# A change to a kernel

A Trainium2 kernel in Tile for eight cores. Each change is traced through the code before it is run; then its result is given, and at the end why.

## The reference

~~~python
import jax, jax.numpy as jnp
from jax import lax
import numpy as np
D_MODEL = 1024
BATCH = 1
SEQ = 1024
DEPTH = 1
CHUNK = 64
Q_BLOCK = 128
SB_HEADS = 8
SB_HEAD_DIM = 64
SB_WIDTH = SB_HEADS * SB_HEAD_DIM
HG_HEADS = 4
HG_HEAD_DIM = 128
HG_WIDTH = HG_HEADS * HG_HEAD_DIM
N_BRANCH = 2
D_FF = 4 * D_MODEL
IN_COLS = 3 * SB_WIDTH + 4 * HG_WIDTH + N_BRANCH * D_MODEL
EPS = 1e-6
kernel_name = "hybrid_stickbreak_hgrn2_gated_merge"
def rmsnorm(x, g):
    xf = x.astype(jnp.float32)
    y = xf * lax.rsqrt(jnp.mean(xf * xf, axis=-1, keepdims=True) + EPS)
    return y * g.astype(jnp.float32)
def split_heads(t, n_heads):
    b, s, w = t.shape
    return t.reshape(b, s, n_heads, w // n_heads).transpose(0, 2, 1, 3)
def merge_heads(t):
    b, h, s, d = t.shape
    return t.transpose(0, 2, 1, 3).reshape(b, s, h * d)
def stick_breaking_attention(q, k, v):
    b, h, s, dh = q.shape
    nb = s // Q_BLOCK
    scale = dh ** -0.5
    qb = q.reshape(b, h, nb, Q_BLOCK, dh).transpose(2, 0, 1, 3, 4)
    kpos = jnp.arange(s)
    def block(args):
        qi, i = args
        qpos = i * Q_BLOCK + jnp.arange(Q_BLOCK)
        z = jnp.einsum('bhqd,bhkd->bhqk', qi, k) * scale
        mask = kpos[None, :] < qpos[:, None]
        log_beta = jax.nn.log_sigmoid(z)
        log_rem = jnp.where(mask, log_beta - z, 0.0)
        between = lax.cumsum(log_rem, axis=3, reverse=True) - log_rem
        w = jnp.where(mask, jnp.exp(log_beta + between), 0.0)
        return jnp.einsum('bhqk,bhkd->bhqd', w, v)
    out = lax.map(block, (qb, jnp.arange(nb)))
    return out.transpose(1, 2, 0, 3, 4).reshape(b, h, s, dh)
def hgrn2_chunkwise(q, k, v, log_f):
    b, h, s, dk = q.shape
    dv = v.shape[-1]
    nc = s // CHUNK
    def to_chunks(t):
        return t.reshape(b, h, nc, CHUNK, t.shape[-1]).transpose(2, 0, 1, 3, 4)
    qc, kc, vc, gc = to_chunks(q), to_chunks(k), to_chunks(v), to_chunks(log_f)
    causal = jnp.arange(CHUNK)[:, None] >= jnp.arange(CHUNK)[None, :]
    def step(state, inp):
        qi, ki, vi, gi = inp
        bcum = jnp.cumsum(gi, axis=2)
        diff = bcum[:, :, :, None, :] - bcum[:, :, None, :, :]
        decay = jnp.exp(jnp.where(causal[:, :, None], diff, -jnp.inf))
        scores = jnp.einsum('bhtd,bhsd,bhtsd->bhts', qi, ki, decay)
        o = jnp.einsum('bhts,bhse->bhte', scores, vi) \
            + jnp.einsum('bhtd,bhde->bhte', qi * jnp.exp(bcum), state)
        b_last = bcum[:, :, -1:, :]
        k_dec = ki * jnp.exp(b_last - bcum)
        state = jnp.exp(b_last[:, :, 0, :])[..., None] * state \
            + jnp.einsum('bhsd,bhse->bhde', k_dec, vi)
        return state, o
    s0 = jnp.zeros((b, h, dk, dv), jnp.float32)
    _, o = lax.scan(step, s0, (qc, kc, vc, gc))
    return o.transpose(1, 2, 0, 3, 4).reshape(b, h, s, dv)
def hybrid_layer(x, layer, norm1_g, w_in, b_gate, lb_logits, hg_norm_g, w_o_sb, w_o_hg, w_out,
                 norm2_g, w_ff1, w_ff2):
    f32 = jnp.float32
    xn = rmsnorm(x, norm1_g[layer])
    u = xn @ w_in[layer].astype(f32)
    c = np.cumsum([SB_WIDTH, SB_WIDTH, SB_WIDTH, HG_WIDTH, HG_WIDTH, HG_WIDTH, HG_WIDTH, D_MODEL])
    q_sb, k_sb, v_sb, f_raw, i_hg, q_hg, g_hg, gate_sb, gate_hg = jnp.split(u, list(c), axis=-1)
    o_sb = stick_breaking_attention(split_heads(q_sb, SB_HEADS), split_heads(k_sb, SB_HEADS),
                                    split_heads(v_sb, SB_HEADS))
    o_sb = merge_heads(o_sb)
    lb_all = jnp.cumsum(jax.nn.softmax(lb_logits.astype(f32), axis=0), axis=0)
    lb = lb_all[layer]
    sig = jax.nn.sigmoid(f_raw)
    f = lb + (1.0 - lb) * sig
    log_f = jnp.log(f)
    k_hg = (1.0 - lb) * jax.nn.sigmoid(-f_raw)
    o_hg = hgrn2_chunkwise(split_heads(jax.nn.silu(q_hg), HG_HEADS), split_heads(k_hg, HG_HEADS),
                           split_heads(i_hg, HG_HEADS), split_heads(log_f, HG_HEADS))
    o_hg = rmsnorm(o_hg, hg_norm_g[layer].reshape(HG_HEADS, 1, HG_HEAD_DIM))
    o_hg = merge_heads(o_hg) * jax.nn.silu(g_hg)
    bg = b_gate[layer].astype(f32)
    g_a = jax.nn.sigmoid(gate_sb + bg[:D_MODEL])
    g_b = jax.nn.sigmoid(gate_hg + bg[D_MODEL:])
    merged = g_a * (o_sb @ w_o_sb[layer].astype(f32)) + g_b * (o_hg @ w_o_hg[layer].astype(f32))
    h = x.astype(f32) + merged @ w_out[layer].astype(f32)
    hn = rmsnorm(h, norm2_g[layer])
    a = jnp.square(jax.nn.relu(hn @ w_ff1[layer].astype(f32)))
    h = h + a @ w_ff2[layer].astype(f32)
    return h
def setup_float32(seed: int = 0) -> dict:
    key = jax.random.key(0)
    ks = jax.random.split(key, 14)
    f32 = jnp.float32
    def nrm(k, shape, fan_in):
        return jax.random.normal(k, shape, f32) * (fan_in ** -0.5)
    return {
        "x": jax.random.normal(ks[0], (BATCH, SEQ, D_MODEL), f32),
        "norm1_g": 1.0 + 0.05 * jax.random.normal(ks[1], (DEPTH, D_MODEL), f32),
        "w_in": nrm(ks[2], (DEPTH, D_MODEL, IN_COLS), D_MODEL),
        "b_gate": 0.05 * jax.random.normal(ks[3], (DEPTH, N_BRANCH * D_MODEL), f32),
        "lb_logits": 0.5 * jax.random.normal(ks[4], (DEPTH + 1, HG_WIDTH), f32),
        "hg_norm_g": 1.0 + 0.05 * jax.random.normal(ks[5], (DEPTH, HG_WIDTH), f32),
        "w_o_sb": nrm(ks[6], (DEPTH, SB_WIDTH, D_MODEL), SB_WIDTH),
        "w_o_hg": nrm(ks[7], (DEPTH, HG_WIDTH, D_MODEL), HG_WIDTH),
        "w_out": nrm(ks[8], (DEPTH, D_MODEL, D_MODEL), D_MODEL),
        "norm2_g": 1.0 + 0.05 * jax.random.normal(ks[9], (DEPTH, D_MODEL), f32),
        "w_ff1": nrm(ks[10], (DEPTH, D_MODEL, D_FF), D_MODEL),
        "w_ff2": nrm(ks[11], (DEPTH, D_FF, D_MODEL), D_FF),
        "final_g": 1.0 + 0.05 * jax.random.normal(ks[12], (D_MODEL,), f32),
    }
def reference_float32(x, norm1_g, w_in, b_gate, lb_logits, hg_norm_g, w_o_sb, w_o_hg, w_out,
              norm2_g, w_ff1, w_ff2, final_g):
    h = x.astype(jnp.float32)
    for layer in range(DEPTH):
        h = hybrid_layer(h, layer, norm1_g, w_in, b_gate, lb_logits, hg_norm_g, w_o_sb, w_o_hg,
                         w_out, norm2_g, w_ff1, w_ff2)
    return rmsnorm(h, final_g).astype(x.dtype)
_drawn_inputs = setup_float32
def setup_float32(seed=0):
    import zlib
    import numpy as np
    out = dict(_drawn_inputs(seed))
    spreads = {}
    factors = {'b_gate': 6.422, 'lb_logits': 2.921, 'hg_norm_g': 3.533}
    for name, (base, spread) in spreads.items():
        noise = np.random.default_rng([zlib.crc32(name.encode()), seed]).standard_normal(out[name].shape)
        drawn = base * np.exp(spread * noise) if base else spread * noise
        out[name] = __import__('jax').numpy.asarray(drawn.astype(out[name].dtype))
    for name, factor in factors.items():
        out[name] = (out[name] * factor).astype(out[name].dtype)
    return out
def setup_inputs():
    return {k: jnp.asarray(v).astype(jnp.bfloat16) for k, v in setup_float32(0).items()}
def reference(**inputs):
    out = reference_float32(**{k: v.astype(jnp.float32) for k, v in inputs.items()})
    return jax.tree.map(lambda v: v.astype(jnp.bfloat16), out)
~~~

## The kernel

This version passes the check below. Parts that the changes do not touch are left out, as marked.

~~~python
from concourse import mybir
import concourse.bass as bass
from concourse.libnrt import get_dma_mask_from_physical, logical_to_physical_core_id
from concourse.replica_groups import CoreAddress
from concourse.masks import make_identity, make_upper_triangular, make_lower_triangular
BF = mybir.dt.bfloat16
F = mybir.dt.float32
AF = mybir.ActivationFunctionType
ALU = mybir.AluOpType
EPS = 1e-6
GROUPS = [list(range(8))]
NEG = -30000.0
CLAMP = 80.0
NW1 = 17
NW2 = 18
PRE = 8
MID = 14
XA = 640
BIG = 1.0e30
def input_shard_spec():
    return {"x": (None, ("core_a", "core_b", "hbm"), None)}
class Buf:
    def __init__(self, cls, make):
        self.cls, self.make, self.tile, self.users = cls, make, None, 0
    def get(self):
        if self.tile is None:
            self.tile = self.make()
        return self.tile
class Plan:
    ENGS = ("PE", "ACT", "DVE", "POOL", "NET")
    LAT = {"PE": 0.2, "ACT": 0.14, "DVE": 0.12, "POOL": 0.15, "NET": 0.0}
    def __init__(self, caps):
        self.ops, self.writer, self.caps = [], {}, dict(caps)
    def op(self, eng, dur, fn, reads=(), writes=(), bufs=(), hold=()):
        deps = {self.writer[n] for n in list(reads) + list(writes) if n in self.writer}
        i = len(self.ops)
        engs = (eng,) if isinstance(eng, str) else eng
        durs = dur if isinstance(dur, tuple) else (dur,) * len(engs)
        self.ops.append(dict(engs=engs, durs=durs, fn=fn, deps=deps, bufs=list(bufs)))
        for b in list(bufs) + list(hold):
            b.users += 1
        for n in writes:
            self.writer[n] = i
        return i
    def emit(self, order):
        assert sorted(i for i, _ in order) == list(range(len(self.ops)))
        done = set()
        for i, e in order:
            o = self.ops[i]
            assert o["deps"] <= done and self.ENGS[e] in o["engs"]
            done.add(i)
            if o["fn"] is not None:
                o["fn"](self.ENGS[e])
def kernel(tc, ins, outs):
    nc = tc.nc
    out = outs[0]
    x = ins["x"]
    w_in = ins["w_in"][0]
    pid = nc.partition_id()
    half = pid % 2
    hp = (pid // 2) * 2
    hd = pid // 2
    def sync_dep(later, earlier):
        tc.add_manual_dep(later.ins, earlier.ins.name, mybir.DependencyInfo(mybir.DependencyClass.Sync, mybir.DependencyReason.DATA), reason="pace")
    def order_dep(later, earlier):
        tc.add_manual_dep(later.ins, earlier.ins.name, mybir.DependencyInfo(mybir.DependencyClass.NoSync, mybir.DependencyReason.DATA), reason="order")
    import contextlib
    es = contextlib.ExitStack()
    per = es.enter_context(tc.sbuf_pool(name="per", bufs=1))
    psum = es.enter_context(tc.psum_pool(name="psum", bufs=1))
    def mm_bank(dt=F, n=512):
        return psum.tile([128, n], dt, tag="mm", bufs=2, name="mmb")
    def z_bank():
        return psum.tile([128, 512], F, tag="z", bufs=4, name="zb")
    W1 = per.tile([128, 8, 4096], BF, tag="W1", name="W1")
    WOS = per.tile([128, 4, 1024], BF, tag="WOS", name="WOS")
    WOH = per.tile([128, 4, 1024], BF, tag="WOH", name="WOH")
    WOUT = per.tile([128, 8, 1024], BF, name="WOUT")
    ident = per.tile([128, 128], BF, name="ident")
    ones = per.tile([128, 128], BF, name="ones")
    prmT = per.tile([128, 40], F, name="prmT")
    xT = per.tile([128, 8, 128], BF, name="xT")
    gT_all = per.tile([128, 8, 2, 128], BF, name="gT_all")
    oR = per.tile([128, 2, 4, 128], BF, name="oR")
    epst = per.tile([128, 1], F, name="epst")
    ph1 = tc.sbuf_pool(name="ph1", bufs=1)
    p1 = ph1.__enter__()
    apool = tc.sbuf_pool(name="att", bufs=1)
    ap = apool.__enter__()
    earlyA = tc.sbuf_pool(name="earlyA", bufs=1, side="right")
    pa = earlyA.__enter__()
    xnT = pa.tile([128, 8, 8, 128], BF, name="xnT")
    orecv = per.tile([128, 2, 8, 128], BF, name="orecv")
    st_all = per.tile([128, 8, 128], BF, name="st_all")
    ccm = tc.collective(replica_groups=GROUPS, shared_outs=[xnT[:], gT_all[:], orecv[:], st_all[:]], sems=8)
    cc = ccm.__enter__()
    nc.scalar.preload_act_table_set("natural_log_exp_and_others")
    whi = pa.tile([128, 8, 128], BF, name="whi")
    wsb = pa.tile([128, 8, 192], BF, name="wsb")
    wg = pa.tile([128, 8, 256], BF, name="wg")
    prm = pa.tile([24, 128], BF, name="prm")
    prm2 = pa.tile([16, 128], BF, name="prm2")
    wh = [pa.tile([128, 8, 128], BF, name="wh%d" % n) for n in range(3)] + [whi]
    earlyX = tc.sbuf_pool(name="earlyX", bufs=1, side="right")
    px = earlyX.__enter__()
    xo = px.tile([128, 1024], BF, name="xo")
    nc.sync.dma_start(out=xo[:, 0:XA], in_=x[0][:, 0:XA])
    nc.scalar.dma_start(out=xo[:, XA:1024], in_=x[0][:, XA:1024])
    nc.scalar.dma_start(out=WOS[:, 0, 0:512], in_=ins["w_o_sb"][0][0:128, 0:512])
    nc.scalar.dma_start(out=prm[0:8, :], in_=ins["norm1_g"][0].rearrange("(a b) -> a b", b=128))
    nc.scalar.dma_start(out=prm[8:16, :], in_=ins["norm2_g"][0].rearrange("(a b) -> a b", b=128))
    wv3 = w_in.rearrange("(c p) f -> p c f", p=128)
    def load_wh(n):
        off = (1536, 2560, 3072, 2048)[n]
        return nc.sync.dma_start(out=wh[n][:], in_=wv3[:, :, bass.ds(hd * 128 + off, 128)])
    def load_sb(n):
        return nc.sync.dma_start(out=wsb[:, :, n * 64:(n + 1) * 64], in_=wv3[:, :, bass.ds(pid * 64 + n * 512, 64)])
    for n in range(3):
        load_sb(n)
    load_wh(0)
    nc.vector.memset(prm2[:], 0.0)
    nc.sync.dma_start(out=prm2[0:2, :], in_=ins["lb_logits"][:, bass.ds(hd * 128, 128)])
    nc.sync.dma_start(out=prm2[2:4, :], in_=ins["b_gate"][0, bass.ds(pid * 256, 256)].rearrange("(a b) -> a b", b=128))
    nc.sync.dma_start(out=prm2[4:5, :], in_=ins["hg_norm_g"][0:1, bass.ds(hd * 128, 128)])
    nc.vector.memset(ones[:], 1.0)
    make_identity(nc, ident[:])
    nc.gpsimd.dma_start(out=prm[16:24, :], in_=ins["final_g"].rearrange("(a b) -> a b", b=128))
    nc.vector.memset(epst[:], EPS)
    wb = z_bank()
    def warm(n, after=None):
        for _ in range(n):
            m_ = nc.tensor.matmul(wb[:, 0:128], lhsT=ones[:], rhs=ones[:], start=True, stop=True, skip_group_check=True)
            if after is not None:
                order_dep(m_, after)
        return m_
    w_ = warm(26)
    pp = mm_bank(BF, 1024)
    order_dep(nc.tensor.transpose(pp[:, 0:24], prm[:], ident[0:24, 0:24]), w_)
    nc.scalar.copy(prmT[:, 0:24], pp[:, 0:24])
    g1T = prmT[:, 0:8]
    g2T = prmT[:, 8:16]
    xnm = px.tile([128, 8, 128], BF, name="xnm")
    ss = p1.tile([128, 2], F, name="ss")
    xnv = xnm[:].rearrange("p c f -> p (c f)")
    nc.scalar.activation(xnv[:, 0:XA], xo[:, 0:XA], AF.Square, accum_out=ss[:, 0:1])
    nc.vector.tensor_tensor_reduce(xnv[:, XA:1024], xo[:, XA:1024], xo[:, XA:1024], 1.0 / 1024, EPS, ALU.mult, ALU.add, ss[:, 1:2])
    rs = p1.tile([128, 1], F, name="rs")
    nc.scalar.activation(rs[:], ss[:, 0:1], AF.Ln, scale=1.0 / 1024, bias=ss[:, 1:2])
    nc.scalar.activation(rs[:], rs[:], AF.Exp, scale=-0.5)
    xn = px.tile([128, 1024], BF, name="xn")
    pts = [psum.tile([128, 1024], BF, tag="z", bufs=4, name="pt") for _ in range(2)]
    for n, (a, b) in enumerate(((0, 2), (2, 8))):
        nc.vector.tensor_scalar(xn[:, a * 128:b * 128], xo[:, a * 128:b * 128], rs[:], None, op0=ALU.mult)
        for c in range(a, b):
            t_ = nc.tensor.transpose(pts[n][:, c * 128:(c + 1) * 128], xn[:, c * 128:(c + 1) * 128], ident[:])
    for q in range(4):
        cs = slice(q * 2, q * 2 + 2)
        ev = nc.vector.tensor_tensor(xnm[:, cs, :], pts[min(q, 1)][:].rearrange("p (c f) -> p c f", f=128)[:, cs, :],
                                g1T[:, cs].unsqueeze(2).to_broadcast([128, 2, 128]), op=ALU.mult)
        inc = cc.remote_dma_broadcast_einops(xnT[:, cs, :, :], xnm[:, cs, :], remote_sem=cc.sems[q], repeat="R p c f -> S p c R f")
    pt2 = mm_bank(BF, 1024)
    for c in range(8):
        m_ = nc.tensor.transpose(pt2[:, c * 128:(c + 1) * 128], xo[:, c * 128:(c + 1) * 128], ident[:])
        order_dep(m_, t_)
    nc.scalar.copy(xT[:].rearrange("p c f -> p (c f)"), pt2[:])
    w_ = warm(24, m_)
    loads = [load_wh(1), load_wh(3), load_wh(2)]
    sync_dep(loads[0], ev)
    loads.append(nc.sync.dma_start(out=wg[:], in_=wv3[:, :, bass.ds(pid * 256 + 3584, 256)]))
    lbd = p1.tile([128, 1], F, name="lbd")
    for q in range(4):
        cc.wait_inc(cc.sems[q], inc, acquire=[xnT[:, q * 2:q * 2 + 2, :, :]])
    earlyX.__exit__(None, None, None)
    earlyB = tc.sbuf_pool(name="earlyB", bufs=1, side="right", reuse_waits="tile")
    wp = earlyB.__enter__()
    ut = p1.tile([128, 128], BF, name="ut")
    make_upper_triangular(nc, ut[:], val=1.0, diag=False)
    negtri = p1.tile([128, 128], BF, name="negtri")
    make_lower_triangular(nc, negtri[:], val=-1.0, diag=True)
    negm = p1.tile([128, 128], BF, name="negm")
    make_lower_triangular(nc, negm[:], val=NEG, diag=True)
    negones = p1.tile([128, 128], BF, name="negones")
    nc.vector.memset(negones[:], -1.0)
    mb = p1.tile([128, 128], BF, name="mb")
    nc.gpsimd.memset(mb[:], 1.0)
    mb3 = mb[:].rearrange("p (n w) -> p n w", w=8)
    nc.gpsimd.affine_select(out=mb3, in_=mb3, pattern=[[-8, 16], [0, 8]], compare_op=ALU.is_ge, fill=0.0, base=0, channel_multiplier=1)
    nc.gpsimd.affine_select(out=mb3, in_=mb3, pattern=[[8, 16], [1, 8]], compare_op=ALU.is_ge, fill=0.0, base=0, channel_multiplier=-1)
    m8 = p1.tile([128, 128], BF, name="m8")
    nc.gpsimd.memset(m8[:], 0.0)
    m83 = m8[:].rearrange("p (n w) -> p n w", w=16)
    nc.gpsimd.memset(m83[:, :, 8:16], 1.0)
    nc.gpsimd.affine_select(out=m83, in_=m83, pattern=[[-16, 8], [0, 16]], compare_op=ALU.is_ge, fill=0.0, base=0, channel_multiplier=1)
    nc.gpsimd.affine_select(out=m83, in_=m83, pattern=[[16, 8], [0, 16]], compare_op=ALU.is_ge, fill=0.0, base=7, channel_multiplier=-1)
    par = p1.tile([128, 8], F, name="par")
    nc.gpsimd.memset(par[:], 0.0)
    nc.gpsimd.memset(par[:].rearrange("p (a b) -> p a b", b=2)[:, :, 1:2], 1.0)
    flO = p1.tile([128, 1], F, name="flO")
    nc.vector.tensor_copy(flO[:], par[:, bass.ds(pid, 1)])
    flE = p1.tile([128, 1], F, name="flE")
    nc.vector.tensor_scalar(flE[:], flO[:], -1.0, 1.0, op0=ALU.mult, op1=ALU.add)
    def load(dst, src, depth=4):
        d = nc.sync.dma_start(out=dst, in_=src)
        sync_dep(d, loads[-depth])
        loads.append(d)
    def stream(dst, src, piece):
        n = dst.shape[1]
        for a in range(0, n, piece):
            load(dst[:, a:a + piece, :], src[a * 128:(a + piece) * 128, :].rearrange("(a p) f -> p a f", p=128))
    load(WOS[:, 0, 512:1024], ins["w_o_sb"][0][0:128, 512:1024])
    stream(WOS[:, 1:4], ins["w_o_sb"][0][128:512], 1)
    stream(WOH, ins["w_o_hg"][0], 1)
    stream(WOUT, ins["w_out"][0], 1)
    def load_w1(i):
        a, hh = divmod(i, 4)
        load(W1[:, a, hh * 1024:(hh + 1) * 1024], ins["w_ff1"][0, a * 128:(a + 1) * 128, hh * 1024:(hh + 1) * 1024])
    for i in range(NW1):
        load_w1(i)
    xnf = xnT[:].rearrange("p c a f -> p c (a f)")
    QT = p1.tile([128, 1024], BF, name="QT")
    KT = p1.tile([128, 1024], BF, name="KT")
    order_dep(nc.vector.memset(KT[64:128, :], 0.0), ev)
    xo_off = bass.ds(half * 4, 4)
    osend = p1.tile([128, 2, 8, 128], BF, name="osend")
    order_dep(nc.vector.memset(osend[:, 0], 0.0), ev)
    incs, exps, last_pv = {}, [None], [None]
    Sz = [[p1.tile([128, 512], BF, name="Sx%d%d" % (g, j)) for j in range(2)] for g in range(2)]
# ... lines 228 to 230 left out
    gsend = p1.tile([128, 2, 8, 128], BF, name="gsend")
    vp = p1.tile([128, 8, 128], BF, name="vp")
    kT = p1.tile([128, 512], BF, name="kT")
    qT = p1.tile([128, 512], BF, name="qT")
    ggT = p1.tile([128, 512], BF, name="ggT")
    iv = p1.tile([128, 4, 128], BF, name="iv")
    Bx = p1.tile([128, 513], F, name="Bx")
    nc.gpsimd.memset(Bx[:, 0:1], 0.0)
    B = Bx[:, 1:513]
    sT = p1.tile([128, 4, 128], BF, name="sT")
    dec = p1.tile([128, 4], F, name="dec")
    S = p1.tile([128, 4, 128], F, name="S")
    Sb = p1.tile([128, 4, 128], BF, name="Sb")
    Sin = p1.tile([128, 128], BF, name="Sin")
    lb = p1.tile([128, 1], F, name="lb")
    omlb = p1.tile([128, 1], F, name="omlb")
    P = Plan({"mm": 2, "z": 4, "oT0": 1, "oT1": 1, "ze": 2, "sp": 4, "wt": 2, "D": 3, "E": 3, "xc": 2, "sg": 2,
              "ki": 1, "qi": 1, "qG": 1, "qb": 1, "S0": 2, "S1": 2, "X64": 1, "X32": 1, "X16": 1, "X8": 1})
    def new(cls):
# ... lines 250 to 255 left out
        if cls in ("oT0", "oT1"):
            return Buf(cls, lambda: psum.tile([128, 512], F, tag=cls, name=cls))
        if cls == "ze":
            return Buf(cls, lambda: ap.tile([128, 512], F, tag="ze", bufs=2, name="e"))
        if cls == "sp":
            return Buf(cls, lambda: ap.tile([128, 512], BF, tag="sp", bufs=4, name="sp"))
        if cls == "wt":
            return Buf(cls, lambda: ap.tile([128, 512], BF, tag="wt", bufs=2, name="wt"))
        if cls == "D":
            return Buf(cls, lambda: p1.tile([128, 512], F, tag="D", bufs=3, name="D"))
        if cls in ("xc", "sg"):
            return Buf(cls, lambda: wp.tile([128, 512], F, tag=cls, bufs=2, name=cls))
        if cls == "E":
            return Buf(cls, lambda: wp.tile([128, 512], BF, tag="E", bufs=3, name="E"))
        if cls in ("ki", "qi", "qG", "qb", "X64", "X32", "X16", "X8"):
            return Buf(cls, lambda: wp.tile([128, 512], BF, tag=cls, name=cls))
        return Buf(cls, lambda: None)
    MM = 0.263
# ... lines 274 to 277 left out
    DP = ("DVE", "POOL")
    def vg(e):
        return nc.gpsimd if e == "POOL" else nc.vector
    for nm, t_ in (("prm2", 8.8), ("xn0", 8.0), ("xn1", 9.45), ("xn2", 10.9), ("xn3", 12.35), ("whq", 14.4), ("whi", 15.9), ("whg", 17.4), ("wg", 18.9)):
        P.op("NET", t_, None, writes=[nm])
    def copy(e, out_, in_):
        return nc.scalar.copy(out_, in_) if e == "ACT" else nc.vector.tensor_copy(out_, in_)
    def v3(ap_):
        return ap_.rearrange("p (c f) -> p c f", f=128)
    bp = new("mmb")
    def par_tr(e):
        nc.tensor.transpose(bp.get()[:, 0:16], prm2[:], ident[0:16, 0:16])
    def par_copy(e):
        nc.vector.tensor_copy(prmT[:, 24:40], bp.get()[:, 0:16])
        nc.vector.tensor_tensor(lbd[:], prmT[:, 24:25], prmT[:, 25:26], op=ALU.subtract)
    def par_exp(e):
        for t_, sc_ in ((lb, -1.0), (omlb, 1.0)):
            nc.scalar.activation(t_[:], lbd[:], AF.Exp, scale=sc_)
    def par_rec(e):
        for t_ in (lb, omlb):
            nc.vector.tensor_scalar(t_[:], t_[:], 1.0, None, op0=ALU.add)
        for t_ in (lb, omlb):
            nc.vector.reciprocal(t_[:], t_[:])
# ... lines 301 to 304 left out
    def qk_mm(b, hh, cs):
        def fn(e):
            for c in cs:
                nc.tensor.matmul(b.get()[:], lhsT=wsb[:, c, 0:128], rhs=xnf[:, c, hh * 512:(hh + 1) * 512], start=(c == 0), stop=(c == 7))
        return fn
    def h_mm(b, n, cs):
        def fn(e):
            for c in cs:
                nc.tensor.matmul(b.get()[:], lhsT=wh[n][:, c, :], rhs=xnT[:, c, xo_off, :].rearrange("p a f -> p (a f)"), start=(c == 0), stop=(c == 7))
        return fn
    def chunks(mk, b, name, reads, extra):
        for q in range(4):
            P.op("PE", 2 * MM, mk(range(q * 2, q * 2 + 2)), reads=["xn%d" % q] + extra, writes=[name], bufs=[b])
# ... lines 318 to 325 left out
    def v_mm(cs):
        def fn(e):
            for c in cs:
                for tb in (7, 6, 5, 4, 3, 2, 1, 0):
                    nc.tensor.matmul(bv.get()[:, tb * 64:(tb + 1) * 64], lhsT=xnT[:, c, tb, :], rhs=wsb[:, c, 128:192], start=(tb == 7 and c == 0), stop=(c == 7), skip_group_check=True)
        return fn
# ... lines 332 to 338 left out
    def clamp(b, xc):
        return lambda e: nc.vector.tensor_scalar(xc.get()[:], b.get()[:], -CLAMP, None, op0=ALU.max)
    def actf(dst, src, f, **kw):
        def fn(e):
            return nc.scalar.activation(dst.get()[:], src.get()[:], f, **kw)
        return fn
# ... lines 345 to 356 left out
    def silu(n, bank, wname, outw, mul):
        b, x_, s_ = new(bank), new("xc"), new("sg")
        chunks(lambda cs: h_mm(b, n, cs), b, "p%d" % n, [], [wname])
        P.op("DVE", dvf(512), clamp(b, x_), reads=["p%d" % n], writes=["x%d" % n], bufs=[b, x_])
        P.op("ACT", act(512, 1), actf(s_, x_, AF.Exp, scale=-1.0), reads=["x%d" % n], writes=["e%d" % n], bufs=[x_, s_])
        P.op("ACT", act(512, 1), actf(s_, s_, AF.Ln, bias=1.0), reads=["e%d" % n], writes=["l%d" % n], bufs=[s_])
        P.op("ACT", act(512, 1), actf(s_, s_, AF.Exp, scale=-1.0), reads=["l%d" % n], writes=["s%d" % n], bufs=[s_])
        P.op("DVE", 0.66, lambda e: mul(x_.get(), s_.get()), reads=["s%d" % n, "prm"], writes=[outw], bufs=[x_, s_])
    silu(1, "oT1", "whq", "qT", lambda x_, s_: nc.vector.tensor_tensor(qT[:], x_[:], s_[:], op=ALU.mult))
    bi = new("mm")
    def i_mm(tb):
        def fn(e):
            for c in range(8):
                nc.tensor.matmul(bi.get()[:, tb * 128:(tb + 1) * 128], lhsT=xnT[:, c, bass.ds(half * 4 + tb, 1), :].rearrange("p a f -> p (a f)"), rhs=whi[:, c, :], start=(tb == 0 and c == 0), stop=(c == 7), skip_group_check=True)
        return fn
# ... lines 372 to 375 left out
    def dsub(eng, D, w, ref, name):
        def fn(e):
            Bv = B.rearrange("p (n w) -> p n w", w=w)
            r_ = (Bx[:, 0:512].rearrange("p (n w) -> p n w", w=w)[:, :, 0:1] if ref is None else Bv[:, :, ref:ref + 1]).to_broadcast([128, 512 // w, w])
            return (nc.gpsimd if e == "POOL" else nc.vector).tensor_tensor(D.get()[:].rearrange("p (n w) -> p n w", w=w), Bv, r_, op=ALU.subtract)
        P.op(eng, (1.0 if eng == "POOL" else 0.6) if isinstance(eng, str) else tuple(1.0 if x_ == "POOL" else 0.6 for x_ in eng), fn, reads=["B"], writes=[name], bufs=[D])
    def expmul(src, sname, val, vname, dst, name, scale=1.0):
        E = new("E")
        bufs = [src] if src is not None else []
        P.op("ACT", act(512, 1), lambda e: nc.scalar.activation(E.get()[:], src.get()[:] if src is not None else B, AF.Exp, scale=scale), reads=[sname], writes=[name + "E"], bufs=bufs + [E])
        P.op(DP, (dvb(512), pol(512)), lambda e: vg(e).tensor_tensor(dst.get()[:], E.get()[:], val[:], op=ALU.mult), reads=[name + "E", vname], writes=[name], bufs=[E, dst])
# ... lines 387 to 393 left out
    def tr(e):
        for c in range(4):
            nc.tensor.transpose(bk.get()[:, c * 128:(c + 1) * 128], ki.get()[:, c * 128:(c + 1) * 128], ident[:])
    P.op("PE", 0.27, tr, reads=["ki"], writes=["kdp"], bufs=[bk, ki])
    P.op(("ACT", "DVE"), (0.48, 0.6), lambda e: copy(e, E_kd.get()[:], bk.get()[:, 0:512]), reads=["kdp"], writes=["kd"], bufs=[bk, E_kd])
    def kv(e):
        for c in range(4):
            nc.tensor.matmul(bkv.get()[:, c * 128:(c + 1) * 128], lhsT=E_kd.get()[:, c * 128:(c + 1) * 128], rhs=iv[:, c, :], start=(c == 0), stop=True, skip_group_check=True)
    P.op("PE", 0.27, kv, reads=["kd", "iv"], writes=["kv"], bufs=[E_kd, bkv])
    def states(e):
        nc.vector.tensor_copy(S[:, 0, :], bkv.get()[:, 0:128])
        for c in range(1, 4):
            nc.vector.scalar_tensor_tensor(S[:, c, :], S[:, c - 1, :], dec[:, c:c + 1], bkv.get()[:, c * 128:(c + 1) * 128], op0=ALU.mult, op1=ALU.add)
    P.op("DVE", 1.37, states, reads=["kv", "dec"], writes=["S"], bufs=[bkv])
    P.op(DP, (0.34, 1.0), lambda e: vg(e).tensor_copy(Sb[:], S[:]), reads=["S"], writes=["Sb"])
    def st_send(e):
        inc = cc.remote_dma_broadcast_einops(st_all[:], Sb[:, 3, :], remote_sem=cc.sems[4], repeat="R p f -> S p R f")
        cc.wait_inc(cc.sems[4], inc, acquire=[st_all[:]])
# ... lines 412 to 415 left out
    for h in (64, 32, 16, 8):
        w = 2 * h
        D, E, X = new("D"), new("E"), new("X%d" % h)
        Xs[h] = X
        dsub(("DVE", "POOL"), D, w, h - 1, "D%d" % h)
        def lexp(e, D=D, E=E, h=h, w=w):
            Dv = D.get()[:].rearrange("p (n w) -> p n w", w=w)
            Ew = E.get()[:].rearrange("p (n w) -> p n w", w=w)
            nc.scalar.activation(Ew[:, :, 0:h], Dv[:, :, 0:h], AF.Exp, scale=-1.0)
            nc.scalar.activation(Ew[:, :, h:w], Dv[:, :, h:w], AF.Exp)
        def lmul(e, E=E, X=X, h=h, w=w, k=0):
            Xv = X.get()[:].rearrange("p (n w) -> p n w", w=w)
            Ev = E.get()[:].rearrange("p (n w) -> p n w", w=w)
            sl, src = ((slice(0, h), kT), (slice(h, w), qT))[k]
            vg(e).tensor_tensor(Xv[:, :, sl], Ev[:, :, sl], src[:].rearrange("p (n w) -> p n w", w=w)[:, :, sl], op=ALU.mult)
# ... lines 431 to 438 left out
    def score(b, l, r):
        def fn(e):
            for c in range(4):
                cs = slice(c * 128, (c + 1) * 128)
                nc.tensor.matmul(b.get()[:, cs], lhsT=l.get()[:, cs], rhs=r.get()[:, cs], start=(c == 0), stop=True, skip_group_check=True)
        return fn
# ... lines 445 to 455 left out
        def lcopy(e, pl=pl, h=h):
            plv = v3(pl.get()[:])
            for j in range(64 // h):
                s0 = j * 2 * h
                nc.vector.tensor_copy(sT[s0:s0 + h, :, s0 + h:s0 + 2 * h], plv[s0:s0 + h, :, s0 + h:s0 + 2 * h])
# ... lines 461 to 465 left out
    def hout(e):
        for c in range(4):
            cs = slice(c * 128, (c + 1) * 128)
            nc.tensor.matmul(po.get()[:, cs], lhsT=iv[:, c, :], rhs=sT[:, c, :], start=(c == 0), stop=False, skip_group_check=True)
            if c > 0:
                nc.tensor.matmul(po.get()[:, cs], lhsT=Sb[:, c - 1, :], rhs=qi.get()[:, cs], start=False, stop=False, skip_group_check=True)
        nc.tensor.matmul(po.get()[:], lhsT=Sin[:], rhs=qG.get()[:], start=False, stop=True, skip_group_check=True)
# ... lines 473 to 478 left out
    def oh_mul(e):
        incs["oh"] = nc.vector.tensor_tensor(osend[:, 0, bass.ds(half * 4, 4), :], v3(po.get()[:]), v3(og.get()[:]), op=ALU.mult)
    P.op("DVE", 0.65, oh_mul, reads=["og"], writes=["oh"], bufs=[og, po])
    def o_send(n):
        def fn(e):
            incs["o"] = cc.remote_dma_broadcast_einops(orecv[:, n], osend[:, n], remote_sem=cc.sems[6 + n], rearrange="R p S f -> S p R f")
        return fn
# ... lines 486 to 502 left out
        def softplus(e, z=z, e_=e_, sp=sp, r=r, lo=lo, diag=diag):
            nc.vector.scalar_tensor_tensor(sp.get()[:, r], e_.get()[:, r], 80.0, z.get()[:, r], op0=ALU.min, op1=ALU.max)
            if diag:
                nc.vector.tensor_tensor(sp.get()[:, lo:lo + 128], sp.get()[:, lo:lo + 128], ut[:], op=ALU.mult)
        P.op("DVE", dvf(n) + (0.26 if diag else 0), softplus, reads=[u_ + "l"], writes=[u_ + "sp"], bufs=[z, e_, sp])
        def tri(e, z=z, sp=sp, r=r, lo=lo, diag=diag, first=first):
            nc.tensor.matmul(z.get()[:, r], lhsT=negtri[:], rhs=sp.get()[:, r], start=False, stop=False, skip_group_check=True)
            if diag:
                nc.tensor.matmul(z.get()[:, lo:lo + 128], lhsT=ident[:], rhs=negm[:], start=False, stop=first, skip_group_check=True)
# ... lines 512 to 519 left out
        def wexp(e, z=z, wt=wt, r=r):
            exps[0] = nc.scalar.activation(wt.get()[:, r], z.get()[:, r], AF.Exp)
# ... lines 522 to 527 left out
        def pv(e, i=i, g=g, wt=wt, r=r, first=first):
            last_pv[0] = nc.tensor.matmul(oT[g].get()[:, r], lhsT=vp[:, i, :], rhs=wt.get()[:, r], start=first, stop=(i == 0), skip_group_check=True)
# ... lines 530 to 535 left out
                def g_mm(e, b=b, n=n, hh=hh, q=q):
                    for c in range(q * 2, q * 2 + 2):
                        nc.tensor.matmul(b.get()[:], lhsT=wg[:, c, n * 128:(n + 1) * 128], rhs=xnf[:, c, hh * 512:(hh + 1) * 512], start=(c == 0), stop=(c == 7))
                P.op("PE", 2 * MM, g_mm, reads=["wg", "xn3"], writes=["gt%d%d" % (n, hh)], bufs=[b])
            def g_ev(e, b=b, n=n, hh=hh):
                if e == "ACT":
                    nc.scalar.activation(gsend[:, n, hh * 4:hh * 4 + 4, :], v3(b.get()[:]), AF.Identity, bias=prmT[:, 26 + n:27 + n])
                else:
                    nc.vector.tensor_scalar(gsend[:, n, hh * 4:hh * 4 + 4, :], v3(b.get()[:]), prmT[:, 26 + n:27 + n], None, op0=ALU.add)
            P.op(("ACT", "DVE"), (0.57, 0.66), g_ev, reads=["gt%d%d" % (n, hh), "prm"], writes=["gs%d%d" % (n, hh)], bufs=[b])
    def g_send(e):
        incs["g"] = cc.remote_dma_broadcast_einops(gT_all[:], gsend[:], remote_sem=cc.sems[5], rearrange="R p n S f -> S p R n f")
# ... lines 548 to 585 left out
    W2a = pw.tile([128, 16, 1024], BF, name="W2a")
# ... lines 587 to 599 left out
    W2b = p2.tile([128, 16, 1024], BF, name="W2b")
# ... lines 601 to 611 left out
    mT = p2.tile([128, 8, 128], BF, name="mT")
    last_wo = [None]
    def wo(W, n, jj, b, other=None):
# ... lines 615 to 618 left out
        t = p2.tile([128, 4, 128], BF, tag="mt%d" % n, bufs=2, name="t")
# ... lines 620 to 638 left out
    hT = p2.tile([128, 8, 128], F, name="hT")
    hg = p2.tile([128, 8, 128], BF, name="hg")
# ... lines 641 to 654 left out
    aT = p2.tile([128, 32, 128], BF, name="aT")
    def ff1(m4, b, ks):
        for j in range(4):
            for k in ks:
                col = (m4 * 4 + j) * 128
                nc.tensor.matmul(b[:, j * 128:(j + 1) * 128], lhsT=W1[:, k, col:col + 128], rhs=hg[:, k, :], start=(j == 0 and k == 0), stop=(k == 7), skip_group_check=True)
# ... lines 661 to 665 left out
    s4 = p2.tile([128, 4, 128], F, tag="rl", bufs=2, name="s4")
# ... lines 667 to 671 left out
    rb = p2.tile([128, 1, 128], F, name="rb")
    nc.scalar.activation(rb[:, 0, :], bst[:, 0:128], AF.Ln, scale=1.0 / 1024, bias=epst[:])
    nc.scalar.activation(rb[:], rb[:], AF.Exp, scale=-0.5)
    for m4 in range(8):
# ... lines 676 to 678 left out
        r = p2.tile([128, 4, 128], F, tag="rl", bufs=2, name="r")
        nc.vector.scalar_tensor_tensor(r[:], fb[m4][:].rearrange("p (c f) -> p c f", f=128), 0.0, rb[:].to_broadcast([128, 4, 128]), op0=ALU.max, op1=ALU.mult)
        nc.scalar.activation(aT[:, m4 * 4:m4 * 4 + 4, :], r[:], AF.Square)
    NT = (80, 48)
    fin = per.tile([80, 2, 8, 1024], BF, tag="W1", name="fin")
# ... lines 684 to 686 left out
    RNG = ((1, 4, 8), (1, 4, 6, 8))
# ... lines 688 to 704 left out
    BLK = (range(0, 6), range(6, 8))
# ... lines 706 to 708 left out
    def ff2(hf, jj, ks):
        nt = NT[hf]
        for k in ks:
            for j, m in enumerate(BLK[jj]):
                nc.tensor.matmul(bbs[hf][jj][:, j * nt:(j + 1) * nt], lhsT=(W2a if k < 16 else W2b)[:, k % 16, m * 128:(m + 1) * 128], rhs=aT[:, k, hf * 80:hf * 80 + nt],
                                 start=(j == 0 and k == 0 and jj == 0), stop=(k == 31), skip_group_check=True)
    for hf, ks in ((0, range(16)), (1, range(PRE))):
        nc.tensor.matmul(bbs[hf][1][:, 0:2 * NT[hf]].rearrange("p (c f) -> p c f", f=NT[hf]), lhsT=ident[:], rhs=h67[:, :, hf * 80:hf * 80 + NT[hf]], start=True, stop=False, skip_group_check=True)
        for jj in range(2):
            ff2(hf, jj, ks)
    ff2(0, 0, range(16, 32))
    ybs = [p2.tile([128, 8, 80], BF, tag="yb", bufs=2, name="yb") for _ in range(2)]
    t0s = [p2.tile([80, 1024], BF, tag="t0", bufs=2, name="t0") for _ in range(2)]
    sqd = orecv[:, 1].rearrange("p a f -> p (a f)")
    dg = p2.tile([128, 8, 128], BF, name="dg")
    for m in range(8):
        nc.gpsimd.tensor_scalar(dg[:, m], ident[:], prmT[:, 16 + m:17 + m], None, op0=ALU.mult)
    def add_h(hf, jj):
        nt, blk = NT[hf], BLK[jj]
        js = slice(blk[0], blk[-1] + 1)
        return nc.vector.tensor_tensor(ybs[hf][:, js, 0:nt], bbs[hf][jj][:, 0:len(blk) * nt].rearrange("p (c f) -> p c f", f=nt), hT[:, js, hf * 80:hf * 80 + nt], op=ALU.add)
    def squares(hf, jj, sq):
        nt, blk = NT[hf], BLK[jj]
        js = slice(blk[0], blk[-1] + 1)
        if jj:
            zv = bbs[hf][1][:, 0:2 * nt].rearrange("p (c f) -> p c f", f=nt)
            nc.scalar.activation(sq[:, js, 0:nt], zv, AF.Square)
            return nc.vector.tensor_copy(ybs[hf][:, js, 0:nt], zv)
        nc.scalar.activation(sq[:, js, 0:nt], ybs[hf][:, js, 0:nt], AF.Square)
    def turn(hf, jj):
        nt, pts = NT[hf], {}
        for m in BLK[jj]:
            if m in (0, 4):
                pts[m] = psum.tile([128, 512], F, tag="oT%d" % (m // 4), name="pt")
            elif m == 6:
                pts[m] = mm_bank()
            o = 0 if m < 4 else 4 if m < 6 else 6
            nc.tensor.matmul(pts[o][0:nt, (m - o) * 128:(m - o + 1) * 128], lhsT=ybs[hf][:, m, 0:nt], rhs=dg[:, m], start=(m == o), stop=True, skip_group_check=True)
        return pts
    def rows(hf, pts):
        for m, pt in pts.items():
            n = 512 if m == 0 else 256
            copy("DVE" if m else "ACT", t0s[hf][0:NT[hf], m * 128:m * 128 + n], pt[0:NT[hf], 0:n])
    sq = orecv[:, 0]
    for hf in range(2):
        nt, t0 = NT[hf], t0s[hf]
        if hf:
            ff2(1, 0, range(MID + 4, 32))
        add_h(hf, 0)
        squares(hf, 0, sq)
        s3 = sqd[:, 0:3 * nt].rearrange("p (a f) -> p a f", f=nt)
        nc.gpsimd.tensor_tensor(s3, sq[:, 0:3, 0:nt], sq[:, 3:6, 0:nt], op=ALU.add)
        if hf:
            ff2(1, 1, range(PRE, 26))
        else:
            ff2(1, 0, range(PRE, PRE + 5))
        pts = turn(hf, 0)
        if hf:
            ff2(1, 1, range(26, 32))
        else:
            ff2(1, 0, range(PRE + 5, MID))
            ff2(0, 1, range(16, 32))
        rows(hf, pts)
        squares(hf, 1, sq)
        if not hf:
            ff2(1, 0, range(MID, MID + 4))
        bss = mm_bank()[0:nt, 0:1]
        for i, l_ in enumerate((s3[:, 0], s3[:, 1], s3[:, 2], sq[:, 6, 0:nt], sq[:, 7, 0:nt])):
            nc.tensor.matmul(bss, lhsT=l_, rhs=ones[:, 0:1], start=(i == 0), stop=(i == 4))
        pts = turn(hf, 1)
        ry = p2.tile([80, 1], F, tag="ry", bufs=2, name="ry")
# ... lines 780 to 787 left out
~~~

## The check

Each version is built for the chip and then run in the instruction-level simulator with its race detector on. The run must end, and the outputs must be finite and agree with the reference within bounds. A version can fail by a data race, a semaphore race, a deadlock, NaN or inf, wrong values, a read of memory that it has not written, or a refusal by the build. The simulator fills memory that was never written with NaN and refuses most reads of bytes that still belong to an earlier tile. Tile gives a tile its slot at its first write; tiles of one tag take their slots in the order in which the code first writes them, while other ready work may be reordered; a deadlock over slots is found when the kernel is built. The race detector takes semaphore waits and drains, with what follows from them, as order. Queue order serves between TensorE's matmuls and transposes, except in the row-tile case below; on another engine it does not order a compute instruction's write after an earlier compute instruction's read, whatever the distance. It also counts as data races, when nothing orders them, two engines on one PSUM bank and 32-partition quadrant, reads included; two matmuls from different row tiles of one tiling mode into one bank and quadrant; and two Pool instructions in which different Q7 cores both read or both write the same 16 partitions, the cores being counted from each operand's start partition. A wait on an engine's compute instruction covers its earlier compute instructions. Most reads of SBUF or PSUM bytes last written under another tensor's name are refused, padding included.

## Change 1, to the kernel above

~~~diff
--- before.py
+++ after.py
@@ -14,7 +14,7 @@
 NW1 = 17
 NW2 = 18
 PRE = 8
-MID = 14
+MID = 12
 XA = 640
 BIG = 1.0e30
 def input_shard_spec():
~~~

### Trace

1. The diff has one hunk: `MID = 14` becomes `MID = 12`. In the printed lines MID appears in three calls, all for half 1, block 0: `ff2(1, 0, range(PRE + 5, MID))`, `ff2(1, 0, range(MID, MID + 4))` and `ff2(1, 0, range(MID + 4, 32))`. They touch PSUM tile `bbs[1][0]` and read `W2a`, `W2b` and `aT`. No shape, tag, semaphore or pool depends on MID in printed lines. The allocation of `bbs` is among the lines left out.

2. Where does each call move? PRE is 8. The first was `range(13, 14)`, k = 13 alone; it is now `range(13, 12)`, which Python makes empty, so nothing is issued. The second was 14..17 and is now 12..15. The third was 18..31 and is now 16..31.

3. Are the operands in bounds and written? For k = 12..15 the selection `(W2a if k < 16 else W2b)[:, k % 16, ...]` gives W2a slots 12 to 15, which exist in `[128, 16, 1024]`. For k = 16..31 it gives W2b slots 0 to 15. `aT` has 32 blocks, filled by `for m4 in range(8)` with four each. The half 1 slice is columns 80 to 127, 48 wide. The output uses columns 0 to 287 at j = 0..5, which is 1152 bytes and fits one bank. `ff2(0, 0, range(16))` and `ff2(0, 0, range(16, 32))` already read all these weight blocks earlier. This closes.

4. Does the empty call drop a start or stop flag? Start needs `j == 0 and k == 0 and jj == 0`. It falls in the first loop, `for hf, ks in ((0, range(16)), (1, range(PRE)))`, with ks = 0..7 for half 1. Stop needs `k == 31`, which is in the third call. Neither sits on k = 13 in the emptied call. The group still opens and ends once.

5. Is any order lost? The moved matmuls stay on TensorE and write the tile they wrote before. The first reader of `bbs[1][0]` is `add_h(1, 0)`, written after `ff2(1, 0, range(MID + 4, 32))` in the hf = 1 trip, so Tile records its dependency on the last matmuls. The half 0 readers use `bbs[0][0]` and `bbs[0][1]`. No new engine pair or wait is introduced, so no race or slot wait arises from these lines.

6. Does each k occur exactly once for half 1, block 0? In issue order:
 - the prologue: k = 0..7;
 - `ff2(1, 0, range(PRE, PRE + 5))` in trip hf = 0: k = 8..12;
 - `range(13, 12)`: none;
 - `range(12, 16)`: k = 12, 13, 14, 15;
 - `range(16, 32)`: k = 16..31.

 With MID = 14 the list was 0..7, 8..12, 13, 14..17, 18..31, each k once. Now k = 12 occurs twice: it ends the `PRE + 5` call, whose bound does not follow MID, and it begins the MID call. No k is missing. The total is 33 passes over six output blocks instead of 32.

7. Could the second pass of k = 12 overwrite rather than add? It has start false. The Trainium skill's PSUM page states that a matmul without `first_mm` accumulates where the has_written bit is set, and that matmul writes set it on their columns. Columns 0 to 287 were written by earlier k, and the printed lines put no later start on that tile. The product for k = 12 is therefore added a second time.

8. How large is the surplus? One k covers 128 of 4096 hidden rows. `aT` holds squared relu values and ff2 sums 32 such blocks; with random weights one block has a spread of about 1/sqrt(32), near 18 percent of the whole feed-forward term. That term is of order one beside a residual of order one to two, so each affected element shifts by roughly a tenth of its scale. Affected are tokens 80..127 of each core's 128 and feature blocks m = 0..5, about 28 percent of the output. The row norm uses these values through `squares`, so blocks 6 and 7 of the same rows change slightly too. bf16 rounding is far smaller than this.

9. Block 1 of half 1 uses 0..7, 8..25 and 26..31 without MID, each once. Half 0 uses 0..15 and 16..31. Both are untouched.

10. The forecast: the build and the orderings hold, all values stay finite, and the doubled k = 12 in `bbs[1][0]` occurs on every schedule. The exact bound of the check is not stated, but a shift of about ten percent over a quarter of the output should exceed it. Wrong values are met first.

Verdict before the run: it gives wrong values (chance of passing: 3 in 100).

### Result

The version gave wrong values.

~~~text
AssertionError: relative error 5.695307e-02 > 2e-2
assert 0.05695306690374473 < 0.02
~~~

## Trying a fix

Step 6 already found this fault: with `MID = 12`, `range(PRE, PRE + 5)` and `range(MID, MID + 4)` both contain k = 12, so `bbs[1][0]` receives that product twice. That surplus is the relative error 5.695307e-02 against the limit 2e-2. A repair must end the first call at MID.

~~~diff
--- before.py
+++ after.py
@@ -762,5 +762,5 @@
             ff2(1, 1, range(PRE, 26))
         else:
-            ff2(1, 0, range(PRE, PRE + 5))
+            ff2(1, 0, range(PRE, min(PRE + 5, MID)))
         pts = turn(hf, 0)
         if hf:
~~~

Half 1, block 0 now takes k = 0..7, 8..11, none, 12..15 and 16..31: each k once, with start at k = 0 and stop at k = 31 unchanged. `MID = 12` stays. One matmul group leaves the stretch before `turn(0, 0)`, on the same engine and tile, so no new tile, wait or engine pair appears. The remaining risk is a dependence on this order in left-out lines, which seems small. Chance of passing: 96 in 100.

The patched version passed the check.

The run confirms the cure in the simulator; the patched version was not run on a chip. `min(PRE + 5, MID)` adds no order and keeps `MID = 12`; before `turn(0, 0)` it gives up one pass of six matmuls. "A repair must end the first call at MID" is too strong: starting the later call at `max(PRE + 5, MID)` also leaves each k once. The prologue's bound PRE stays unguarded should MID fall below 8.

## Why change 1 failed

The rule comes from the code: the ranges given to one accumulator must partition k = 0..31. As the calls stood, that needed MID to be at least PRE + 5, because an empty `range(PRE + 5, MID)` does not pull back the call before it. The first kernel was protected by PRE + 5 = 13 lying below MID = 14. A chip would add the same product twice and return wrong values (not run).

The trace in hindsight. The forecast was right. Step 6 decided it, by listing every k for half 1, block 0; its recount to 33 passes holds. Step 7 supplied the reason why the repeat adds rather than overwrites. Step 8's size was an estimate from random weights, and step 10 could only expect it to exceed a bound that was not stated; the run confirmed that it does. The allocation of `bbs` was left out, so step 7's absence of a later start rested on the printed lines alone.

To carry over. When a constant that splits an accumulation over k is changed, list the k values of every call on that accumulator, the empty ranges included, and check that each occurs exactly once, since neighbouring bounds may hang on another constant.
